# A change to a kernel

A Trainium2 kernel in Tile. Each change is traced through the code before it is run; then its result is given, and at the end why.

## The inputs

From the reference program:

~~~python
D_MODEL = 1024
BATCH = 1
SEQ = 512
DEPTH = 2
N_Q_HEADS = 8
N_KV_HEADS = 2
HEAD_DIM = 64
ATTN_WIDTH = N_Q_HEADS * HEAD_DIM
KV_WIDTH = N_KV_HEADS * HEAD_DIM
WINDOW = 128
ATTN_BLOCK = 128
GMLP_GROUPS = 4
GMLP_GROUP_DIM = 128
GMLP_WIDTH = GMLP_GROUPS * GMLP_GROUP_DIM
CHUNK = 128
SPLITS = (ATTN_WIDTH, KV_WIDTH, KV_WIDTH, ATTN_WIDTH,
          GMLP_WIDTH, GMLP_WIDTH, GMLP_WIDTH, D_MODEL, D_MODEL)
IN_WIDTH = sum(SPLITS)
ALPHA = (2 * DEPTH) ** 0.25
BETA = (8 * DEPTH) ** -0.25
LN_EPS = 1e-5
NSA_HEADS = 8
NSA_GROUPS = 2
NSA_HPG = NSA_HEADS // NSA_GROUPS
CMP_LEN = 32
CMP_STRIDE = 16
CMP_HIDDEN = 256
SEL_BLK = 64
N_SEL = 16
WINDOW_2 = 512
DSA_HEADS = 8
DSA_KV_RANK = 128
IDX_HEADS = 8
IDX_DIM = 64
DSA_TOPK = 256
DIFF_HEADS = 8
DIFF_DIM = 64
D_FF = 4 * D_MODEL
NUM_BUCKETS = 32
MAX_DISTANCE = 128
REL_HEADS = NSA_HEADS + DSA_HEADS
QBLK = 128
N_EVEN = (DEPTH + 1) // 2
N_ODD = DEPTH // 2
ALPHA_2 = (2 * DEPTH) ** 0.25
BETA_2 = (8 * DEPTH) ** -0.25
def setup_inputs(seed=0):
    out = dict(first_inputs(seed))
    for name, value in second_inputs(seed + 1).items():
        if name != "x":
            out[name + "_2"] = value
    return out
def setup_inputs(seed=0):
    import zlib
    import numpy as np
    out = dict(_drawn_inputs(seed))
    spreads = {}
    factors = {'b_in': 8.0,
     'attn_sinks': 8.0,
     'gmlp_ln_g': 8.0,
     'gmlp_ln_b': 8.0,
     'w_spatial': 2.811,
     'b_spatial': 8.0,
     'ada_b_2': 3.633,
     'nsa_pe_k_2': 8.0,
     'nsa_w1_k_2': 3.494,
     'nsa_w2_k_2': 3.588,
     'dsa_kv_norm_2': 8.0,
     'diff_subln_2': 8.0}
    for name, (base, spread) in spreads.items():
        noise = np.random.default_rng([zlib.crc32(name.encode()), seed]).standard_normal(out[name].shape)
        drawn = base * np.exp(spread * noise) if base else spread * noise
        out[name] = __import__('jax').numpy.asarray(drawn.astype(out[name].dtype))
    for name, factor in factors.items():
        out[name] = (out[name] * factor).astype(out[name].dtype)
    return out
~~~

## The kernel

This version passes the check below. Parts that the changes do not touch are left out, as marked.

~~~python
import math
from contextlib import ExitStack
from types import SimpleNamespace
import numpy as np
import concourse.bass as bass
from concourse import mybir
from concourse.masks import make_identity
F32 = mybir.dt.float32
F32R = mybir.dt.float32r
BF16 = mybir.dt.bfloat16
AF = mybir.ActivationFunctionType
ALU = mybir.AluOpType
AX = mybir.AxisListType
PSUM = bass.MemoryType.PSUM
DRAM = bass.MemoryType.DRAM
P = 128
S = 512
NT = S // P
D = 1024
KD = D // P
ALPHA = 4.0 ** 0.25
EPS = 1e-5
NEG = 1e30
def _c(a):
    return np.ascontiguousarray(a)
def fpack(w):
    k, c = w.shape
    return _c(w.reshape(k // P, P, c // P, P).transpose(2, 1, 0, 3).reshape(c // P, P, k))
def bpack(wa, wg):
    def one(w):
        return w.reshape(4, P, -1, P).transpose(2, 1, 0, 3).reshape(-1, P, 512)
    return _c(np.concatenate([one(wa), one(wg)], 2))
def tpack(w, n=512):
    k, c = w.shape
    return _c(w.reshape(k // 256, 2, P, c // n, n).transpose(3, 0, 2, 1, 4).reshape(-1, P, 2 * n))
def cols(v):
    v = v.reshape(-1, P)
    return _c(v.T)
# ... lines 39 to 103 left out
def bucket_table():
    n = np.arange(640) - 127
    nf = np.maximum(n, 1).astype(np.float32)
    large = 16 + (np.log(nf / np.float32(16)) / np.float32(math.log(8)) * np.float32(16)).astype(np.int32)
    b = np.where(n < 16, n, np.minimum(large, 31))
    t = np.zeros((33, 640), np.float32)
    t[:32] = (np.arange(32)[:, None] == b) & (n >= 0)
    t[32] = np.where(n < 0, NEG, 0.0)
    return t
class Ctx:
    def __init__(g, ctx, tc, A):
        nc = tc.nc
        g.tc, g.nc, g.A = tc, nc, A
        pool = lambda name, bufs, **k: ctx.enter_context(tc.tile_pool(name=name, bufs=bufs, **k))
# ... lines 118 to 127 left out
    def psum(g):
        return g.psp.tile([P, 512], F32, tag="ps", name="ps")
    def t2(g, shape=(P, 512), dtype=F32, name="t2"):
        return g.t2p.tile(list(shape), dtype, tag="t2", name=name)
    def k8(g, shape, dtype=F32, name="k8"):
        return g.k8p.tile(list(shape), dtype, tag="k8", name=name)
    def small(g, shape, name, bufs=2):
        return g.sm.tile([P] + list(shape), F32, tag=name, name=name, bufs=bufs)
    def _load(g, j):
        if j < len(g.plan) and j not in g.raws:
            ap, whole = g.plan[j]
            n = ap.shape[-1]
            r = g.rawp.tile([P, 1024], F32, tag="raw", name="raw")
            g.nc.sync.dma_start(r[:, :n], ap)
            g.raws[j] = (r, n, whole)
    def _split(g, j):
        if j < len(g.plan) and j not in g.parts:
            g._load(j)
            r, n, whole = g.raws[j]
            if whole:
                g.parts[j] = r
                return
            t = g.k8([P, 2, 1024], F32R, name="hl")
            g.nc.scalar.copy(t[:, 0, :n], r[:, :n])
            g.nc.vector.tensor_tensor(t[:, 1, :n], r[:, :n], t[:, 0, :n].bitcast(F32), op=ALU.subtract)
            g.parts[j] = t
    def take(g, ap, ahead=2):
        j = g.taken
        want = g.plan[j][0]
        assert (want.tensor.name, want.offset) == (ap.tensor.name, ap.offset), (j, want, ap)
        g.taken += 1
        for i in range(j, j + ahead + 1):
            g._split(i)
        for i in range(j, j + ahead + RAW):
            g._load(i)
        g.raws.pop(j)
        return g.parts.pop(j)
    def spawn(g, gen, rate):
        s = [gen, rate, 0.0]
        g.sides.append(s)
        return s
    def tick(g, cost):
        for s in list(g.sides):
            s[2] = min(s[2] + cost * s[1], 4.0)
            while s[2] > 0:
                c = next(s[0], None)
                if c is None:
                    g.sides.remove(s)
                    break
                if c is BLOCKED:
                    s[2] = 0.0
                    break
                s[2] -= c
    def until(g, s, done):
        while s in g.sides and not done():
            if next(s[0], None) is None:
                g.sides.remove(s)
    def join(g, s, also=0.0):
        while s in g.sides:
            c = next(s[0], None)
            if c is None:
                g.sides.remove(s)
                break
            assert c is not BLOCKED
            if also:
                others = [o for o in g.sides if o is not s]
                keep, g.sides = g.sides, others
                g.tick(c * also)
                g.sides = [o for o in keep if o is s or o in g.sides]
RAW = 4
BLOCKED = "blocked"
MM = 0.216
class Later:
    def __init__(self):
        self.n, self.ev = 0, {}
    def at(self, delay, fn):
        self.ev.setdefault(self.n + delay, []).append((delay, fn))
    def step(self):
        c = 0.05
        todo = self.ev.pop(self.n, [])
        i = 0
        while i < len(todo):
            c += todo[i][1]() or 0.0
            todo += self.ev.pop(self.n, [])
            i += 1
        self.n += 1
        return c
    def run(self, units):
        for u in units:
            if u is BLOCKED:
                yield self.step() if self.ev else BLOCKED
                continue
            self.at(0, lambda: u(self))
            yield self.step()
        while self.ev:
            yield self.step()
def m3(g, out, ah, al, bh, bl, start, stop):
    mm = g.nc.tensor.matmul
    mm(out, ah, bh, start=start, stop=False)
    mm(out, ah, bl, start=False, stop=False)
    mm(out, al, bh, start=False, stop=stop)
def group(g, w, x, kc=KD, base=0, ps=None, cols=slice(0, S), xk=None):
    ps = g.psum() if ps is None else ps
    w4 = w[:, :, base:base + kc * P].rearrange("p a (k m) -> p a k m", k=kc)
    xk = xk or (lambda k: (x[:, 0, k], x[:, 1, k]))
    for k in range(kc):
        xh, xl = xk(k)
        m3(g, ps[:, cols], w4[:, 0, k], w4[:, 1, k], xh[:, cols], xl[:, cols], k == 0, k == kc - 1)
        if k % 2:
            g.tick(6 * MM * (cols.stop - cols.start) / S)
    return ps
def first_groups(g, aps, x, evacs):
    ws = [g.take(ap) for ap in aps]
    pss = [g.psum() for _ in aps]
    for j in range(len(aps)):
        group(g, ws[j], x, ps=pss[j], cols=slice(0, 256))
        if g.pend:
            g.pend.pop(0)()
    while g.pend:
        g.pend.pop(0)()
    for j in range(len(aps)):
        group(g, ws[j], x, ps=pss[j], cols=slice(256, 512))
        evacs[j](pss[j])
def tout(g, w, lhs, evac, n=512, first=0, stride=None, norm=None):
# ... lines 252 to 254 left out
    for h in range(nh):
        last = norm is not None and h == nh - 1
        late = 3 if last else 1
        acc = [g.psum()[:, :n] for _ in range(NT)]
        def step(wt, c, t):
            for k in range(2):
                lh, ll = lhs(t, 2 * c + k)
                m3(g, acc[t], lh, ll, wt[:, 0, k], wt[:, 1, k], 2 * c + k == 0, 2 * c + k == KD - 1)
            g.tick(6 * MM * n / 512)
        def get(c):
            return g.take(w[h * stride + first + c])[:, :, :2 * n].rearrange("p a (k m) -> p a k m", k=2)
# ... lines 266 to 280 left out
def rstd_of(g, var, n=1, mult=None):
    nc = g.nc
    e = g.small([n], "e")
    if mult is None:
        nc.gpsimd.tensor_scalar(e, var, EPS, None, op0=ALU.add)
    else:
        nc.gpsimd.tensor_scalar(e, var, mult, EPS, op0=ALU.mult, op1=ALU.add)
    r = g.small([n], "rs")
    nc.gpsimd.tensor_tensor(r, e, g.mhalf.to_broadcast([P, n]), op=ALU.pow)
    return r
def row(g, dram):
    t = [g.t2(name="row") for _ in range(2)]
    for h in range(2):
        g.nc.sync.dma_start(t[h], dram[h * 512:(h + 1) * 512].partition_broadcast(P))
    return t
class Norm:
    def __init__(n, g, x, cols, grow, brow, out=None):
        n.g, n.x, n.cols, n.grow, n.brow, n.out = g, x, cols, grow, brow, out
        n.st, n.xn = {}, {}
        n.xT = None if out is not None else g.xp.tile([P, 2, KD, S], F32R, tag="xT", name="xT")
    def stats(n, t, h):
        if h == 0:
            n.st[t] = n.g.small([2, 6], "st", bufs=5)
        n.g.nc.vector.bn_stats(n.st[t][:, h], n.x[:, t, h * 512:(h + 1) * 512])
    def start(n, t):
# ... lines 306 to 308 left out
        r = rstd_of(g, mv[:, 1:2])
        nm = g.small([1], "nmr")
        nc.vector.scalar_tensor_tensor(nm, mv[:, 0:1], -1.0, r, op0=ALU.mult, op1=ALU.mult)
        n.xn[t] = [g.t2(name="xn") for _ in range(2)]
        for h in range(2):
            nc.scalar.activation(n.xn[t][h], n.x[:, t, h * 512:(h + 1) * 512], AF.Identity, bias=nm, scale=r)
            if n.out is not None:
                eng = nc.vector
# ... lines 317 to 319 left out
    def features(n, t):
        if n.out is not None:
            return
        g, nc = n.g, n.g.nc
        sc, bc = n.cols
        tok = slice(t * P, (t + 1) * P)
        for h in range(2):
            ps = g.psum()
            full = g.t2(name="full")
            for k in range(4):
                nc.tensor.transpose(ps[:, k * P:(k + 1) * P], n.xn[t][h][:, k * P:(k + 1) * P], g.ident)
            for k in range(4):
                kk = 4 * h + k
                nc.scalar.activation(full[:, k * P:(k + 1) * P], ps[:, k * P:(k + 1) * P], AF.Identity,
                                     bias=bc[:, kk:kk + 1], scale=sc[:, kk:kk + 1])
            f3 = full.rearrange("p (k m) -> p k m", k=4)
            hi, lo = n.xT[:, 0, 4 * h:4 * h + 4, tok], n.xT[:, 1, 4 * h:4 * h + 4, tok]
            nc.vector.tensor_copy(hi, f3)
            nc.vector.tensor_tensor(lo, f3, hi.bitcast(F32), op=ALU.subtract)
    def residual(n):
        if n.out is not None:
            return
        g, nc = n.g, n.g.nc
        for t in range(NT):
            for h in range(2):
                s = slice(h * 512, (h + 1) * 512)
                nc.gpsimd.tensor_tensor(n.xn[t][h], n.xn[t][h], n.grow[h], op=ALU.mult)
                nc.gpsimd.tensor_tensor(n.x[:, t, s], n.xn[t][h], n.brow[h], op=ALU.add)
def ln_rows(g, gd, bd, add=None):
    nc = g.nc
    gr, br = row(g, gd), row(g, bd)
    for h in range(2):
        nc.gpsimd.tensor_scalar(gr[h], gr[h], ALPHA, None, op0=ALU.mult)
        nc.gpsimd.tensor_scalar(br[h], br[h], ALPHA, None, op0=ALU.mult)
    if add is not None:
        a = row(g, add)
        for h in range(2):
            nc.gpsimd.tensor_tensor(br[h], br[h], a[h], op=ALU.add)
    return gr, br
def ln_cols(g, dram):
    t = g.small([2, 8], "lncol")
    g.nc.sync.dma_start(t, dram)
    return t[:, 0], t[:, 1]
def mod_cols(g, gb, sh, sc):
    nc = g.nc
    t = g.small([2, 8], "modc")
    nc.vector.scalar_tensor_tensor(t[:, 0], sc, 1.0, gb[0], op0=ALU.add, op1=ALU.mult)
    nc.vector.scalar_tensor_tensor(t[:, 1], sc, 1.0, gb[1], op0=ALU.add, op1=ALU.mult)
    nc.vector.tensor_tensor(t[:, 1], t[:, 1], sh, op=ALU.add)
    return t[:, 0], t[:, 1]
def softmax(g, ps, w, bias, nm, sm, first=1e25, p=None):
    nc = g.nc
    p = g.t2(name="p")[:, :w] if p is None else p
    nc.vector.tensor_tensor_reduce(out=p, in0=ps, in1=bias, scale=1.0, scalar=first, op0=ALU.add, op1=ALU.min,
                                   accum_out=nm)
    nc.scalar.activation(p, p, AF.Exp, bias=nm, scale=-1.0, accum_out=sm)
    return p
def by_key(g, blocks, act):
    nc = g.nc
    tp = g.psum()
    for b, p in enumerate(blocks):
        nc.tensor.transpose(tp[:, b * P:(b + 1) * P], p, g.ident)
    w = len(blocks) * P
    pT = g.t2(name="pT")
    (nc.scalar.copy if act else nc.vector.tensor_copy)(pT[:, :w], tp[:, :w])
    return pT
def to_features(g, o, hi, lo, col=None):
    nc = g.nc
    ps = g.psum()
    for t in range(NT):
        nc.tensor.transpose(ps[:, t * P:(t + 1) * P], o[:, t], g.ident)
    if col is None:
        nc.scalar.copy(hi, ps)
        nc.vector.tensor_tensor(lo, ps, hi.bitcast(F32), op=ALU.subtract)
    else:
        nc.scalar.activation(hi, ps, AF.Copy, scale=col)
        nc.vector.scalar_tensor_tensor(lo, ps, col, hi.bitcast(F32), op0=ALU.mult, op1=ALU.subtract)
    return 4 * 0.06
def two_parts(g, hi, lo, src):
    g.nc.scalar.copy(hi, src)
    g.nc.vector.tensor_tensor(lo, src, hi.bitcast(F32), op=ALU.subtract)
LOOK = 3
def plan1(A, l):
    wf = A["b1_wf"][l]
    f = lambda *js: [(wf[j], False) for j in js]
    t = lambda w: [(w[j], False) for j in range(w.shape[0])]
    out = f(0, 1, 2, 3, 4, 5) + t(A["b1_wv"][l]) + f(*range(6, 18))
    for c in range(8):
        out += f(18 + 2 * c, 19 + 2 * c) + [(A["b1_wb"][l, c], False)]
    return out + t(A["b1_wo"][l])
def block1_layer(g, l, x, xT, rows, cols):
    nc, A = g.nc, g.A
    wf = A["b1_wf"][l]
    nf = wf.shape[0]
    bcol = g.small([nf], "bcol")
    nc.sync.dma_start(bcol, A["b1_bcol"][l])
    hcol = g.small([nf], "hcol")
    nc.gpsimd.tensor_scalar(hcol, bcol, 0.5, None, op0=ALU.mult)
    brow, gln = row(g, A["b1_brow"][l]), row(g, A["b1_gln"][l])
    sink = g.small([8], "sink")
    nc.sync.dma_start(sink, A["b1_sink"][l].partition_broadcast(P))
    nsink = g.small([8], "nsink")
    nc.gpsimd.tensor_scalar(nsink, sink, -1.0, None, op0=ALU.mult)
    kT, vt = g.t2(name="kT"), g.t2(name="v")
    v = vt.rearrange("p (t c) -> p t c", t=NT)
    q = g.k8([P, 4, S], name="q")
    def ev_k(ps):
        nc.vector.tensor_scalar(kT, ps, bcol[:, 0:1], None, op0=ALU.add)
    def ev_q(c, j):
        return lambda ps: nc.vector.tensor_scalar(q[:, c], ps, bcol[:, j:j + 1], -0.125, op0=ALU.add, op1=ALU.mult)
    first_groups(g, [wf[0], wf[1], wf[2]], xT, [ev_k, ev_q(0, 1), ev_q(1, 2)])
    w = g.take(wf[3]).rearrange("p a (k m) -> p a k m", k=KD)
    ps = g.psum()
    for t in range(NT):
        s = slice(t * P, (t + 1) * P)
        for k in range(KD):
            m3(g, ps[:, s], xT[:, 0, k, s], xT[:, 1, k, s], w[:, 0, k], w[:, 1, k], k == 0, k == KD - 1)
        g.tick(6 * MM)
    nc.vector.tensor_tensor(vt, ps, brow[1], op=ALU.add)
    for c in (2, 3):
        ev_q(c, c + 2)(group(g, g.take(wf[c + 2]), xT))
    vg = g.k8([P, NT, 512], name="vg")
    als = [alibi(g, 0), alibi(g, 1)]
    def ev_vg(t, h, ps):
        nc.vector.tensor_tensor(vg[:, t], ps, brow[0], op=ALU.add)
        nc.scalar.activation(vg[:, t], vg[:, t], AF.Gelu)
    tout(g, A["b1_wv"][l], lambda t, k: (xT[:, 0, k, t * P:(t + 1) * P], xT[:, 1, k, t * P:(t + 1) * P]), ev_vg)
    u = g.k8([P, 4, S], name="u")
    for c in range(4):
        ps = group(g, g.take(wf[6 + c]), xT)
        nc.scalar.activation(u[:, c], ps, AF.Gelu, bias=bcol[:, 6 + c:7 + c])
    y = {}
    attn = g.spawn(Later().run(attend1(g, q, kT, v, sink, nsink, y, als)), 0.45)
    def silu_group(dst, j):
        ps = group(g, g.take(wf[j]), xT)
        th = g.t2(name="th")
        nc.scalar.activation(th, ps, AF.Tanh, bias=hcol[:, j:j + 1], scale=0.5)
        nc.vector.tensor_scalar(dst, ps, bcol[:, j:j + 1], 0.5, op0=ALU.add, op1=ALU.mult)
        nc.vector.scalar_tensor_tensor(dst, th, 1.0, dst, op0=ALU.add, op1=ALU.mult)
    ws = g.t2((P, 4, P), name="ws")
    nc.sync.dma_start(ws, A["b1_ws"][l])
    nc.gpsimd.affine_select(out=ws, in_=ws, pattern=[[0, 4], [1, P]], compare_op=ALU.is_ge, fill=0.0,
                            base=0, channel_multiplier=-1)
    bs = g.t2((P, 4, P), name="bs")
    nc.sync.dma_start(bs.rearrange("p a b -> p (a b)"), A["b1_bs"][l].partition_broadcast(P))
    def vnorm():
        for t in range(NT):
            st = g.small([6], "vst")
            nc.vector.bn_stats(st, vg[:, t])
            mv = g.small([2], "mv")
            nc.vector.bn_aggr(mv, st)
            r = rstd_of(g, mv[:, 1:2])
            nc.vector.tensor_scalar(vg[:, t], vg[:, t], mv[:, 0:1], r, op0=ALU.subtract, op1=ALU.mult)
            nc.gpsimd.tensor_tensor(vg[:, t], vg[:, t], gln[0], op=ALU.mult)
            nc.gpsimd.tensor_tensor(vg[:, t], vg[:, t], gln[1], op=ALU.add)
            yield 1.0
    vn = g.spawn(vnorm(), 0.3)
    za = g.k8([P, 4, S], name="za")
    for c in range(4):
        silu_group(za[:, c], 10 + c)
    zg = g.k8([P, 4, S], name="zg")
    yg = [g.k8([P, 2, 2, S], F32R, name="yg") for _ in range(2)]
    def mix(c):
        nc.gpsimd.tensor_tensor(u[:, c], u[:, c], zg[:, c], op=ALU.mult)
        ps = g.psum()
        for t in range(NT):
            nc.tensor.matmul(ps[:, t * P:(t + 1) * P], vg[:, t, c * P:(c + 1) * P], ws[:, c], start=True, stop=True)
        m = zg[:, c].rearrange("p (t c) -> p t c", t=NT)
        nc.vector.tensor_tensor(m, ps.rearrange("p (t c) -> p t c", t=NT), bs[:, c:c + 1, :].to_broadcast([P, NT, P]), op=ALU.add)
        nc.vector.tensor_tensor(zg[:, c], zg[:, c], u[:, c], op=ALU.mult)
        two_parts(g, yg[c // 2][:, 0, c % 2], yg[c // 2][:, 1, c % 2], zg[:, c])
    for c in range(4):
        silu_group(zg[:, c], 14 + c)
        if c == 0:
            g.join(vn)
        else:
            mix(c - 1)
    g.join(attn)
    mix(3)
    ya = [g.k8([P, 2, 2, S], F32R, name="ya") for _ in range(2)]
    def attn_out(c):
        ps = g.psum()
        for t in range(NT):
            nc.tensor.transpose(ps[:, t * P:(t + 1) * P], y[c][:, t], g.ident)
        nc.vector.tensor_tensor(za[:, c], ps, za[:, c], op=ALU.mult)
        two_parts(g, ya[c // 2][:, 0, c % 2], ya[c // 2][:, 1, c % 2], za[:, c])
    for c in range(3):
        attn_out(c)
    mg = []
    def merge(c, th, w):
        if c % 2 == 0:
            mg.append(g.k8([P, 2, 2, S], F32R, name="mg"))
        for b, yy in enumerate((ya, yg)):
            ps = group(g, w, None, 4, 512 * b, xk=lambda k: (yy[k // 2][:, 0, k % 2], yy[k // 2][:, 1, k % 2]))
            nc.vector.scalar_tensor_tensor(th[b], th[b], 1.0, ps, op0=ALU.add, op1=ALU.mult)
        nc.gpsimd.tensor_tensor(th[0], th[0], th[1], op=ALU.add)
        hi, lo = mg[c // 2][:, 0, c % 2], mg[c // 2][:, 1, c % 2]
        nc.scalar.activation(hi, th[0], AF.Copy, scale=0.5)
        nc.vector.scalar_tensor_tensor(lo, th[0], 0.5, hi.bitcast(F32), op0=ALU.mult, op1=ALU.subtract)
    for c in range(8):
        th = []
        for b in range(2):
            j = 18 + 2 * c + b
            ps = group(g, g.take(wf[j]), xT)
            if c == 0 and b == 0:
                attn_out(3)
            s = g.t2(name="th")
            nc.scalar.activation(s, ps, AF.Tanh, bias=hcol[:, j:j + 1], scale=0.5)
            th.append(s)
        merge(c, th, g.take(A["b1_wb"][l, c]))
    norm = Norm(g, x, cols(), *rows())
    def ev(t, h, ps):
        nc.vector.tensor_tensor(x[:, t, h * 512:(h + 1) * 512], x[:, t, h * 512:(h + 1) * 512], ps, op=ALU.add)
        norm.stats(t, h)
    tout(g, A["b1_wo"][l], lambda t, k: (mg[k // 2][:, 0, k % 2, t * P:(t + 1) * P], mg[k // 2][:, 1, k % 2, t * P:(t + 1) * P]),
         ev, norm=norm)
    return norm.xT
def alibi(g, c):
    nc = g.nc
    al = g.t2((P, 2, 2 * P), name="al")
    for a in range(2):
        nc.sync.dma_start(al[:, a], g.A["c_alibi"])
        nc.gpsimd.tensor_scalar(al[:, a], al[:, a], 2.0 ** -(c + 4 * a + 1), None, op0=ALU.mult)
    return al
def attend1(g, q, kT, v, sink, nsink, y, als):
    nc = g.nc
    for c in range(4):
        if c < 2:
            als.append(alibi(g, c + 2))
        st = SimpleNamespace(nm=g.small([NT, 2], "nm"), sums=g.small([NT, 2], "sums"), pv=g.psum())
        for t in range(NT):
            yield lambda pl: unit1(g, pl, c, t, q, kT, v, sink, nsink, y, als[c], st)
def unit1(g, pl, c, t, q, kT, v, sink, nsink, y, al, st):
    nc = g.nc
    nb = 2 if t else 1
    w = nb * P
    sc = g.psum().rearrange("p (a c) -> p a c", a=2)
    p = g.t2((P, 2, 2 * P), name="p")
    for a in range(2):
        h = c + 4 * a
        r = slice(64 * a, 64 * a + 64)
        nc.tensor.matmul(sc[:, a, :w], q[r, c, t * P:(t + 1) * P], kT[r, (t + 1 - nb) * P:(t + 1) * P],
                         start=True, stop=True)
        softmax(g, sc[:, a, :w], w, al[:, a, 2 * P - w:], st.nm[:, t, a:a + 1], st.sums[:, t, a:a + 1],
                first=nsink[:, h:h + 1], p=p[:, a, :w])
    def s2():
        pT = by_key(g, [p[:, a, b * P:(b + 1) * P] for a in range(2) for b in range(nb)], t % 2)
        pl.at(1, lambda: s3(pT))
        return 2 * nb * 0.06
    def s3(pT):
        for a in range(2):
            for b in range(nb):
                nc.tensor.matmul(st.pv[:, (2 * t + a) * 64:(2 * t + a + 1) * 64],
                                 pT[:, (a * nb + b) * P:(a * nb + b + 1) * P],
                                 v[:, t + 1 - nb + b, a * 64:a * 64 + 64], start=b == 0, stop=b == nb - 1)
        if t == NT - 1:
            es = g.small([NT, 2], "es")
            sk = sink.rearrange("p (a c) -> p c a", a=2)[:, c:c + 1].to_broadcast([P, NT, 2])
            nc.vector.tensor_tensor(es, st.nm, sk, op=ALU.add)
            nc.scalar.activation(es, es, AF.Exp)
            nc.vector.tensor_tensor(es, es, st.sums, op=ALU.add)
            nc.vector.reciprocal(es, es)
            y[c] = g.t2((P, NT, P), name="y")
            nc.vector.tensor_tensor(y[c].rearrange("p t (a d) -> p t a d", a=2),
                                    st.pv.rearrange("p (t a d) -> p t a d", t=NT, a=2),
                                    es.unsqueeze(3).to_broadcast([P, NT, 2, 64]), op=ALU.mult)
        return 2 * nb * 0.11
    pl.at(LOOK, s2)
    return 2 * w * 4 / 2400
def start(g):
    nc, A = g.nc, g.A
    g.ident = g.const.tile([P, P], F32, name="ident")
    make_identity(nc, g.ident)
    g.identb = g.const.tile([P, P], BF16, name="identb")
    nc.gpsimd.tensor_copy(g.identb, g.ident)
    g.mhalf = g.const.tile([P, 1], F32, name="mhalf")
    nc.gpsimd.memset(g.mhalf, -0.5)
    xT = g.xp.tile([P, 2, KD, S], F32R, tag="xT", name="xT")
    for k in range(4):
        raw = g.k8([P, 2, S], name="rawx")
        nc.sync.dma_start(raw, A["xT"][:, 2 * k:2 * k + 2])
        nc.scalar.copy(xT[:, 0, 2 * k:2 * k + 2], raw)
        nc.vector.tensor_tensor(xT[:, 1, 2 * k:2 * k + 2], raw, xT[:, 0, 2 * k:2 * k + 2].bitcast(F32), op=ALU.subtract)
        if k < RAW:
            g._load(k)
    return xT
def residual0(g, x):
    nc, A = g.nc, g.A
    for t in range(NT):
        nc.sync.dma_start(x[:, t], A["x"][:, t])
    b = row(g, A["b1_rows"][0, 0])
    for t in range(NT):
        for h in range(2):
            s = slice(h * 512, (h + 1) * 512)
            nc.gpsimd.tensor_scalar(x[:, t, s], x[:, t, s], ALPHA, None, op0=ALU.mult)
            nc.gpsimd.tensor_tensor(x[:, t, s], x[:, t, s], b[h], op=ALU.add)
def ada_start(g):
    nc, A = g.nc, g.A
    c = g.const.tile([P, 8], F32, name="cact")
    nc.sync.dma_start(c, A["c_col"])
    th = g.const.tile([P, 8], F32, name="cth")
    nc.scalar.activation(th, c, AF.Tanh, scale=0.5)
    nc.vector.tensor_scalar(th, th, 1.0, 0.5, op0=ALU.add, op1=ALU.mult)
    nc.vector.tensor_tensor(c, c, th, op=ALU.mult)
    g.cact = c
    g.ones = g.const.tile([P, 1], F32, name="ones")
    nc.gpsimd.memset(g.ones, 1.0)
    g.adab = g.const.tile([P, 2, 48], F32, name="adab")
    nc.sync.dma_start(g.adab, A["ada_bcol"])
    g.adac = g.const.tile([P, 2, 4, 8], F32, name="adac")
    g.grow = {(l, i): g.dr.tile([1, D], F32, name=f"grow{l}{i}") for l in range(2) for i in range(2)}
def ada(g, l):
    nc, A = g.nc, g.A
    def load(n):
        j, k = divmod(n, KD)
        r = g.t2(name="adar")
        nc.sync.dma_start(r, A["ada_w"][l, k * P:(k + 1) * P, j * 512:(j + 1) * 512])
        return r
    rs = [load(0), load(1)]
    for j in range(12):
        acc = g.t2(name="acc")
        piece, half = j // 2, j % 2
        if piece in (2, 5):
            b = g.t2((1, 512), name="adab")
            nc.sync.dma_start(b, A["ada_b"][l:l + 1, j * 512:(j + 1) * 512])
        for k in range(KD):
            r = rs.pop(0)
            if k == 0:
                nc.vector.tensor_scalar(acc, r, g.cact[:, 0:1], None, op0=ALU.mult)
            else:
                nc.vector.scalar_tensor_tensor(acc, r, g.cact[:, k:k + 1], acc, op0=ALU.mult, op1=ALU.add)
            if j * KD + k + 2 < 12 * KD:
                rs.append(load(j * KD + k + 2))
            yield 1.0
        yield 1.0
        ps = g.psum()
        if piece in (2, 5):
            nc.tensor.matmul(ps[0:1, :], g.ones, acc, start=True, stop=True)
            nc.vector.scalar_tensor_tensor(b, ps[0:1, :], 1.0, b, op0=ALU.add, op1=ALU.add)
            nc.sync.dma_start(g.grow[l, piece // 3][:, half * 512:(half + 1) * 512], b)
        else:
            for m in range(4):
                nc.tensor.matmul(ps[:, m:m + 1], acc[:, m * P:(m + 1) * P], g.ones, start=True, stop=True)
            c = {0: 0, 1: 1, 3: 2, 4: 3}[piece]
            nc.vector.tensor_tensor(g.adac[:, l, c, half * 4:half * 4 + 4], ps[:, 0:4],
                                    g.adab[:, l, piece * 8 + half * 4:piece * 8 + half * 4 + 4], op=ALU.add)
        yield 1.0
def chain(first, done, then):
    yield from first
    done.add(True)
    yield from then
def bias_vectors(g):
    nc, A = g.nc, g.A
    w = g.const.tile([33, 16], F32, name="rb")
    nc.gpsimd.memset(w[32:33], 1.0)
    nc.sync.dma_start(w[0:32], A["rel_bias"])
    nc.vector.tensor_scalar(w[0:32], w[0:32], -1.0, None, op0=ALU.mult)
    g.bvec = g.dr.tile([16, 640], F32, name="bvec")
    for h in range(2):
        oh = g.t2((33, 320), name="oh")
        nc.sync.dma_start(oh, A["c_bucket"][:, h * 320:(h + 1) * 320])
        ps = g.psum()
        nc.tensor.matmul(ps[0:16, 0:320], w, oh, start=True, stop=True)
        s = g.t2((16, 320), name="bvs")
        nc.vector.tensor_copy(s, ps[0:16, 0:320])
        nc.sync.dma_start(g.bvec[:, h * 320:(h + 1) * 320], s)
def bias_tile(g, h):
    t = g.t2(name="bt")
    src = bass.AP(tensor=g.bvec.tensor, offset=g.bvec.offset + h * 640, ap=[[1, P], [1, 512]])
    g.nc.sync.dma_start(t, src)
    return t
def bias_cols(t, first, n, step=1):
    c = t[:, 511 - first:512 - first]
    return bass.AP(tensor=c.tensor, offset=c.offset, ap=[list(c.ap[0]), [-step, n]])
def plan_even(A):
    f = lambda *js: [(A["ev_wf"][j], False) for j in js]
    t = lambda w, whole=False: [(w[j], whole) for j in range(w.shape[0])]
    return (f(0, 1, 2, 3) + t(A["ev_wt"]) + t(A["nsa_w1k"], True) + t(A["nsa_w1v"], True) + f(4, 5, 6, 10, 7, 11, 8, 12, 9, 13, 14, 15, 16)
            + t(A["ev_wo"]))
def by_token(xT):
    return lambda t, k: (xT[:, 0, k, t * P:(t + 1) * P], xT[:, 1, k, t * P:(t + 1) * P])
def even_mixer(g, xT):
    nc, A = g.nc, g.A
    wf = A["ev_wf"]
    vv = g.k8([P, 4, 512], name="vv")
    ks, kw = vv[:, 0], vv[:, 1]
    vs, vw = vv[:, 2].rearrange("p (t c) -> p t c", t=NT), vv[:, 3].rearrange("p (t c) -> p t c", t=NT)
    blocks = {}
    def ev_c(s):
        def ev(ps):
            blocks[s] = blocks_of(g, ps, s)
        return ev
    first_groups(g, [wf[0], wf[1], wf[2]], xT,
                 [lambda ps: nc.scalar.copy(ks, ps), lambda ps: nc.vector.tensor_copy(kw, ps), ev_c("k")])
    ev_c("v")(group(g, g.take(wf[3]), xT))
    ckv = g.t2((P, NT, P), name="ckv")
    gates = g.small([NT, 8, 3], "gates", 1)
    iw = g.small([NT, 8], "iw", 1)
    ss = g.small([NT], "ss")
    def ev(t, h, ps):
        nc.vector.tensor_copy(vs[:, t], ps[:, 0:128])
        nc.scalar.copy(vw[:, t], ps[:, 128:256])
        nc.vector.tensor_copy(ckv[:, t], ps[:, 256:384])
        junk = g.t2(name="junk")
        nc.scalar.activation(junk[:, :P], ps[:, 256:384], AF.Square, accum_out=ss[:, t:t + 1])
        nc.scalar.activation(gates[:, t].rearrange("p h b -> p (h b)"), ps[:, 384:408], AF.Tanh, scale=0.5)
        nc.vector.tensor_scalar(iw[:, t], ps[:, 408:416], 8 ** -0.5 * 64 ** -0.5, None, op0=ALU.mult)
# ... lines 727 to 740 left out
    def q_group(c, j):
        q[c] = g.t2(name="q")
        nc.scalar.mul(q[c], group(g, g.take(wf[j]), xT), -0.125)
    q_group(0, 4)
    ps = g.psum()
    for b in range(2):
        nc.tensor.matmul(ps[:, 0:62], w2k[:, b], hk[:, b], start=b == 0, stop=b == 1)
    nc.vector.tensor_copy(kc[0:64, 0:31], ps[0:64, 0:31])
    nc.scalar.copy(kc[64:128, 0:31], ps[64:128, 31:62])
    ps = g.psum()
    for a in range(2):
        for b in range(2):
            nc.tensor.matmul(ps[0:31, a * 64:a * 64 + 64], hv[:, b, a * 31:a * 31 + 31], w2v[:, b], start=b == 0, stop=b == 1)
    nc.vector.tensor_copy(vc[0:31], ps[0:31, 0:128])
    oT = []
    nsa = g.spawn(Later().run(nsa_units(g, q, ks, kw, vs, vw, kc, vc, gates, oT)), 0.7)
    ik = g.t2(name="ik")
    nc.scalar.copy(ik, group(g, g.take(wf[5]), xT))
    isc = {t: g.t2(name="isc") for t in range(1, NT)}
    idx = [(c, a, t) for c in range(4) for a in range(2) for t in range(1, NT)]
    pend = []
    def idx_unit(iq, c, a, t):
        w = (t + 1) * P
        r = slice(64 * a, 64 * a + 64)
        ps = g.psum()
        nc.tensor.matmul(ps[:, :w], iq[r, t * P:(t + 1) * P], ik[r, :w], start=True, stop=True)
        rel = g.t2(name="rel")
        nc.scalar.activation(rel[:, :w], ps[:, :w], AF.Relu)
        h = 2 * c + a
        if h == 0:
            nc.vector.tensor_scalar(isc[t][:, :w], rel[:, :w], iw[:, t, 0:1], None, op0=ALU.mult)
        else:
            nc.vector.scalar_tensor_tensor(isc[t][:, :w], rel[:, :w], iw[:, t, h:h + 1], isc[t][:, :w],
                                           op0=ALU.mult, op1=ALU.add)
        g.tick(w * 4 / 2400)
    for c in range(4):
        iq = g.t2(name="iq")
        nc.vector.tensor_copy(iq, group(g, g.take(wf[6 + c]), xT))
        for a in range(2):
            for t in range(1, NT):
                idx_unit(iq, c, a, t)
        if c < 3:
            q_group(c + 1, 10 + c)
    for t in range(1, NT):
        nc.gpsimd.affine_select(out=isc[t][:, t * P:(t + 1) * P], in_=isc[t][:, t * P:(t + 1) * P], pattern=[[-1, P]],
                                compare_op=ALU.is_ge, fill=-1e30, base=0, channel_multiplier=1)
    masks = {}
    topk = g.spawn(top_k(g, isc, masks), 1.0)
    wuk, wuv = g.t2(name="wuk"), g.t2(name="wuv")
    nc.sync.dma_start(wuk, A["dsa_wuk"])
    nc.sync.dma_start(wuv, A["dsa_wuv"])
    dq = {}
    def dq_group(c):
        dq[c] = g.t2(name="dq")
        nc.scalar.mul(dq[c], group(g, g.take(wf[13 + c]), xT), -0.125)
    ckT = g.t2(name="ckT")
    ps = g.psum()
    for t in range(NT):
        nc.tensor.transpose(ps[:, t * P:(t + 1) * P], ckv[:, t], g.ident)
    nc.vector.tensor_copy(ckT, ps)
    dq_group(0)
    dk = g.k8([P, 4, S], name="dk")
    for c in range(4):
        ps = g.psum()
        nc.tensor.matmul(ps, wuk[:, c * P:(c + 1) * P], ckT, start=True, stop=True)
        nc.scalar.copy(dk[:, c], ps)
        g.tick(0.85)
    dv = g.k8([P, NT, 512], name="dv")
    for t in range(NT):
        ps = g.psum()
        nc.tensor.matmul(ps, ckT[:, t * P:(t + 1) * P], wuv, start=True, stop=True)
        nc.vector.tensor_copy(dv[:, t], ps)
        g.tick(0.85)
    for c in range(1, 4):
        dq_group(c)
    g.join(nsa, also=1.0)
    g.join(topk)
    dsa = g.spawn(Later().run(dsa_units(g, dq, dk, dv, masks, oT)), 1.0)
    g.join(dsa)
    return oT
def blocks_of(g, ps, s):
    nc = g.nc
    qt = g.k8([P, 2, 16, 64], name="qt")[:, 0]
    for par in range(2):
        for a in range(2):
            src = ps[a * 64:a * 64 + 64, par:par + 1]
            src = bass.AP(tensor=src.tensor, offset=src.offset, ap=[list(src.ap[0]), [2, 16], [16, 31]])
            dst = qt[par * 64:par * 64 + 64, :, a * 31:a * 31 + 31]
            if par:
                nc.scalar.copy(dst, src)
            else:
                nc.vector.tensor_copy(dst, src)
    pe = g.small([16], "pe")
    nc.sync.dma_start(pe, g.A["nsa_pe" + s])
    nc.vector.tensor_copy(qt[:, :, 62], pe)
    return qt
def compress(g, qt, s):
    nc, A = g.nc, g.A
    hid = [g.psum(), g.psum()]
    for c in range(4):
        w1 = g.take(A["nsa_w1" + s][c]).rearrange("p (a b) -> p a b", a=4)
        for j in range(4):
            for b in range(2):
                nc.tensor.matmul(hid[b][:, :63], w1[:, j, b * P:(b + 1) * P], qt[:, 4 * c + j, :63],
                                 start=c + j == 0, stop=c == 3 and j == 3)
    out = g.small([2, 62], "cmp" + s, 1)
    pb = g.small([2], "peb")
    for b in range(2):
        nc.vector.tensor_copy(pb[:, b:b + 1], hid[b][:, 62:63])
        nc.scalar.activation(out[:, b], hid[b][:, :62], AF.Gelu_apprx_tanh, bias=pb[:, b:b + 1])
    return out
def top_k(g, isc, masks):
    nc = g.nc
    for t in range(1, NT):
        w = (t + 1) * P
        acc = isc[t]
        for _ in range(16):
            m8 = g.small([8], "m8")
            nc.vector.max(m8, acc[:, :w])
            nc.vector.match_replace(out=acc[:, :w], in_to_replace=m8, in_values=acc[:, :w], imm_value=-3e38)
            yield 1.2
        masks[t] = g.t2((P, 512), BF16, name="tm")
        nc.vector.tensor_scalar(masks[t][:, :w], acc[:, :w], -2e38, 2.0 ** 100, op0=ALU.is_gt, op1=ALU.mult)
        yield 0.3
def new_part(g, oT):
    oT.append(g.k8([P, 2, 2, S], F32R, name="oT"))
def nsa_units(g, q, ks, kw, vs, vw, kc, vc, gates, oT):
    nc = g.nc
    bts = [[bias_tile(g, 0), bias_tile(g, 4)]]
    for c in range(4):
        while c not in q:
            yield BLOCKED
        if c < 3:
            bts.append([bias_tile(g, c + 1), bias_tile(g, c + 5)])
        if c % 2 == 0:
            new_part(g, oT)
        st = SimpleNamespace(sums=g.small([3, NT, 2], "sums6"), nm=g.small([3, NT, 2], "nm6"), o=g.t2((P, NT, P), name="o"),
                             bt=bts[c], q=q[c], part=(oT[c // 2][:, 0, c % 2], oT[c // 2][:, 1, c % 2]))
        st.gates = gates.rearrange("p t (a c) b -> p b t a c", a=2)[:, :, :, :, c]
        for b in range(3):
            st.pv = pv = g.psum()
            for a in range(2):
                if b == 0:
                    yield lambda pl: cmp_unit(g, pl, st, pv, a, kc, vc)
                else:
                    for t in range(NT):
                        yield lambda pl: nsa_unit(g, pl, st, pv, a, b, t, *((ks, vs) if b == 1 else (kw, vw)))
def nsa_branch(g, pl, st, pv, b):
    nc = g.nc
    s = st.sums[:, b]
    nc.vector.tensor_scalar(s, s, 1e-30, None, op0=ALU.max)
    nc.vector.reciprocal(s, s)
    nc.vector.tensor_tensor(s, s, st.gates[:, b], op=ALU.mult)
    o = st.o if b == 0 else g.t2((P, NT, P), name="ob")
    nc.vector.tensor_tensor(o.rearrange("p t (a d) -> p t a d", a=2), pv.rearrange("p (t a d) -> p t a d", t=NT, a=2),
                            s.unsqueeze(3).to_broadcast([P, NT, 2, 64]), op=ALU.mult)
    if b:
        (nc.gpsimd if b == 1 else nc.vector).tensor_tensor(st.o, st.o, o, op=ALU.add)
    if b == 2:
        pl.at(2, lambda: to_features(g, st.o, *st.part))
def cmp_unit(g, pl, st, pv, a, kc, vc):
    nc = g.nc
    r = slice(64 * a, 64 * a + 64)
    ps = g.psum()
    p = g.t2((P, NT, P), name="p")
    for t in range(NT):
        n = 8 * t + 7
        nc.tensor.matmul(ps[:, t * 32:t * 32 + n], st.q[r, t * P:(t + 1) * P], kc[r, :n], start=True, stop=True)
        softmax(g, ps[:, t * 32:t * 32 + n], n, bias_cols(st.bt[a], 415 - 128 * t, n, 16), st.nm[:, 0, t, a:a + 1],
                st.sums[:, 0, t, a:a + 1], p=p[:, t, :n])
    def s2():
        tp = g.psum()
        pT = g.t2(name="pT")
        for t in range(NT):
            n = 8 * t + 7
            nc.tensor.transpose(tp[:n, t * P:(t + 1) * P], p[:, t, :n], g.ident)
            nc.vector.tensor_copy(pT[:n, t * P:(t + 1) * P], tp[:n, t * P:(t + 1) * P])
        pl.at(1, lambda: s3(pT))
        return 4 * 0.06
    def s3(pT):
        for t in range(NT):
            n = 8 * t + 7
            nc.tensor.matmul(pv[:, (2 * t + a) * 64:(2 * t + a + 1) * 64], pT[:n, t * P:(t + 1) * P],
                             vc[:n, a * 64:a * 64 + 64], start=True, stop=True)
        if a == 1:
            nsa_branch(g, pl, st, pv, 0)
        return 4 * 0.11
    pl.at(LOOK, s2)
    return 4 * 0.1
def nsa_unit(g, pl, st, pv, a, b, t, k, v):
    nc = g.nc
    r = slice(64 * a, 64 * a + 64)
    w = (t + 1) * P
    ps = g.psum()
    nc.tensor.matmul(ps[:, :w], st.q[r, t * P:(t + 1) * P], k[r, :w], start=True, stop=True)
    p = softmax(g, ps[:, :w], w, bias_cols(st.bt[a], 512 - w, w), st.nm[:, b, t, a:a + 1], st.sums[:, b, t, a:a + 1])
    def s2():
        pT = by_key(g, [p[:, n * P:(n + 1) * P] for n in range(t + 1)], b == 1)
        pl.at(1, lambda: s3(pT))
        return (t + 1) * 0.06
    def s3(pT):
        for n in range(t + 1):
            nc.tensor.matmul(pv[:, (2 * t + a) * 64:(2 * t + a + 1) * 64], pT[:, n * P:(n + 1) * P],
                             v[:, n, a * 64:a * 64 + 64], start=n == 0, stop=n == t)
        if a == 1 and t == NT - 1:
            nsa_branch(g, pl, st, pv, b)
        return (t + 1) * 0.11
    pl.at(LOOK, s2)
    return w * 4 / 2400
def dsa_units(g, q, k, v, masks, oT):
    nc = g.nc
    bts = [[bias_tile(g, 8), bias_tile(g, 9)]]
    for c in range(4):
        if c < 3:
            bts.append([bias_tile(g, 8 + 2 * (c + 1) + a) for a in range(2)])
        if c % 2 == 0:
            new_part(g, oT)
        st = SimpleNamespace(sums=g.small([NT, 2], "sums"), nm=g.small([NT, 2], "nm"), pv=g.psum(), bt=bts[c], q=q[c],
                             k=k[:, c], part=(oT[2 + c // 2][:, 0, c % 2], oT[2 + c // 2][:, 1, c % 2]))
        for a in range(2):
            for t in range(NT):
                yield lambda pl: dsa_unit(g, pl, st, c, a, t, v, masks)
def dsa_unit(g, pl, st, c, a, t, v, masks):
    nc = g.nc
    r = slice(64 * a, 64 * a + 64)
    w = (t + 1) * P
    h = 2 * c + a
    ps = g.psum()
    nc.tensor.matmul(ps[:, :w], st.q[r, t * P:(t + 1) * P], st.k[r, :w], start=True, stop=t == 0)
    if t:
        nc.tensor.matmul(ps[:, :w], g.identb, masks[t][:, :w], start=False, stop=True)
    p = softmax(g, ps[:, :w], w, bias_cols(st.bt[a], 512 - w, w), st.nm[:, t, a:a + 1], st.sums[:, t, a:a + 1])
    def s2():
        pT = by_key(g, [p[:, n * P:(n + 1) * P] for n in range(t + 1)], t % 2)
        pl.at(1, lambda: s3(pT))
        return (t + 1) * 0.06
    def s3(pT):
        for n in range(t + 1):
            nc.tensor.matmul(st.pv[:, (2 * t + a) * 64:(2 * t + a + 1) * 64], pT[:, n * P:(n + 1) * P],
                             v[:, n, h * 64:h * 64 + 64], start=n == 0, stop=n == t)
        if a == 1 and t == NT - 1:
            s = st.sums
            nc.vector.tensor_scalar(s, s, 1e-30, None, op0=ALU.max)
            nc.vector.reciprocal(s, s)
            o = g.t2((P, NT, P), name="o")
            nc.vector.tensor_tensor(o.rearrange("p t (a d) -> p t a d", a=2),
                                    st.pv.rearrange("p (t a d) -> p t a d", t=NT, a=2),
                                    s.unsqueeze(3).to_broadcast([P, NT, 2, 64]), op=ALU.mult)
            pl.at(2, lambda: to_features(g, o, *st.part))
        return (t + 1) * 0.11
    pl.at(LOOK, s2)
    return w * 4 / 2400 + 0.1
LAMBDA_INIT = 0.8 - 0.6 * math.exp(-0.3 * 1)
def plan_odd(A):
    f = lambda *js: [(A["od_wf"][j], False) for j in js]
    t = lambda w: [(w[j], False) for j in range(w.shape[0])]
    return f(0, 1, 2) + t(A["od_wv"]) + f(*range(3, 16)) + t(A["od_wo"])
def odd_mixer(g, xT):
    nc, A = g.nc, g.A
    wf = A["od_wf"]
    lam = g.t2((P, 4, 64), name="lam")
    nc.sync.dma_start(lam.rearrange("p a b -> p (a b)"), A["diff_lam"].partition_broadcast(P))
    l4 = lam.rearrange("p (a b) c -> p a b c", a=2)
    nc.vector.tensor_tensor(l4[:, :, 0], l4[:, :, 0], l4[:, :, 1], op=ALU.mult)
    ls = g.small([2], "ls")
    nc.vector.tensor_reduce(ls, l4[:, :, 0], axis=AX.X, op=ALU.add)
    nc.scalar.activation(ls, ls, AF.Exp)
    nlam = g.small([1], "nlam", 1)
    nc.vector.tensor_tensor(nlam, ls[:, 1:2], ls[:, 0:1], op=ALU.subtract)
    nc.vector.tensor_scalar(nlam, nlam, -LAMBDA_INIT, None, op0=ALU.add)
    sub = g.small([1], "sub", 1)
    nc.sync.dma_start(sub, A["diff_subln"])
    nc.vector.tensor_scalar(sub, sub, 1.0 - LAMBDA_INIT, None, op0=ALU.mult)
    q, k = {}, {}
    def ev_q(h):
        def ev(ps):
            q[h] = g.t2(name="q")
            nc.scalar.mul(q[h], ps, -0.125)
        return ev
    def ev_k(h):
        def ev(ps):
            k[h] = g.t2(name="k")
            nc.vector.tensor_copy(k[h], ps)
        return ev
    first_groups(g, [wf[0], wf[1], wf[2]], xT, [ev_q(0), ev_k(0), ev_q(1)])
    v = [g.k8([P, NT, 512], name="v") for _ in range(2)]
    def ev(t, h, ps):
        (nc.scalar.copy if t % 2 else nc.vector.tensor_copy)(v[h][:, t], ps)
    tout(g, A["od_wv"], by_token(xT), ev)
    oT = []
    diff = g.spawn(Later().run(diff_units(g, q, k, v, nlam, sub, oT)), 0.85)
    for j in range(3, 16):
        (ev_k if j % 2 else ev_q)(j // 2)(group(g, g.take(wf[j]), xT))
    g.join(diff)
    return oT
def diff_units(g, q, k, v, nlam, sub, oT):
    bts = [[bias_tile(g, 0), bias_tile(g, 1)]]
    for h in range(8):
        while h not in k:
            yield BLOCKED
        if h < 7:
            bts.append([bias_tile(g, 2 * h + 2 + m) for m in range(2)])
        if h % 2 == 0:
            new_part(g, oT)
        st = SimpleNamespace(sums=g.small([NT, 2], "sums"), nm=g.small([NT, 2], "nm"), ss=g.small([NT], "ss"), pv=g.psum(),
                             bt=bts[h], q=q[h], k=k[h], part=(oT[h // 2][:, 0, h % 2], oT[h // 2][:, 1, h % 2]))
        for t in range(NT):
            yield lambda pl: diff_unit(g, pl, st, h, t, v[h // 4], nlam, sub)
def diff_unit(g, pl, st, h, t, v, nlam, sub):
    nc = g.nc
    w = (t + 1) * P
    p = []
    for m in range(2):
        r = slice(64 * m, 64 * m + 64)
        ps = g.psum()
        nc.tensor.matmul(ps[:, :w], st.q[r, t * P:(t + 1) * P], st.k[r, :w], start=True, stop=True)
        p.append(softmax(g, ps[:, :w], w, bias_cols(st.bt[m], 512 - w, w), st.nm[:, t, m:m + 1], st.sums[:, t, m:m + 1]))
    def s1():
        s = st.sums[:, t]
        nc.vector.reciprocal(s, s)
        nc.vector.tensor_tensor(s[:, 1:2], s[:, 1:2], nlam, op=ALU.mult)
        nc.scalar.activation(p[1], p[1], AF.Copy, scale=s[:, 1:2])
        nc.vector.scalar_tensor_tensor(p[0], p[0], s[:, 0:1], p[1], op0=ALU.mult, op1=ALU.add)
    def s2():
        pT = by_key(g, [p[0][:, n * P:(n + 1) * P] for n in range(t + 1)], True)
        pl.at(1, lambda: s3(pT))
        return (t + 1) * 0.06
    def s3(pT):
        for n in range(t + 1):
            nc.tensor.matmul(st.pv[:, t * P:(t + 1) * P], pT[:, n * P:(n + 1) * P], v[:, n, (h % 4) * P:(h % 4 + 1) * P],
                             start=n == 0, stop=n == t)
        junk = g.t2(name="junk")
        nc.scalar.activation(junk[:, :P], st.pv[:, t * P:(t + 1) * P], AF.Square, accum_out=st.ss[:, t:t + 1])
        if t == NT - 1:
            rs = rstd_of(g, st.ss, NT, 1.0 / 128)
            o = g.t2((P, NT, P), name="o")
            nc.vector.tensor_tensor(o, st.pv.rearrange("p (t d) -> p t d", t=NT), rs.unsqueeze(2).to_broadcast([P, NT, P]), op=ALU.mult)
            pl.at(2, lambda: to_features(g, o, *st.part, sub))
        return (t + 1) * 0.22
# ... lines 1080 to 1082 left out
def mixer_out(g, wname, oT, x, l, cols, rows):
# ... lines 1084 to 1086 left out
    def ev(t, h, ps):
        s = slice(h * 512, (h + 1) * 512)
        tmp = g.t2(name="tmp")
        nc.vector.tensor_tensor(tmp, ps, g1[h], op=ALU.mult)
        nc.vector.tensor_tensor(x[:, t, s], x[:, t, s], tmp, op=ALU.add)
        norm.stats(t, h)
# ... lines 1093 to 1095 left out
def plan_mlp(A, l):
    out = []
    for qr in range(4):
        out += [(A["mlp_w1"][l, 8 * qr + f], False) for f in range(8)]
        out += [(A["mlp_w2"][l, 16 * h + 4 * qr + c], False) for h in range(2) for c in range(4)]
    return out
def mlp(g, l, x, xT, cols, rows, out=None):
# ... lines 1103 to 1105 left out
    for qr in range(4):
        hid = []
        def ev_h(f):
            def ev(ps):
                if f % 2 == 0:
                    hid.append(g.k8([P, 2, 2, S], F32R, name="hid"))
                r = g.t2(name="r")
                nc.scalar.activation(r, ps, AF.Relu)
                nc.vector.tensor_tensor(r, r, r, op=ALU.mult)
                two_parts(g, hid[f // 2][:, 0, f % 2], hid[f // 2][:, 1, f % 2], r)
            return ev
# ... lines 1117 to 1123 left out
        def ev(t, h, ps):
            s = slice(h * 512, (h + 1) * 512)
            tmp = g.t2(name="tmp")
            nc.vector.tensor_tensor(tmp, ps, g2[h], op=ALU.mult)
            (nc.vector if norm else nc.gpsimd).tensor_tensor(x[:, t, s], x[:, t, s], tmp, op=ALU.add)
            if norm:
                norm.stats(t, h)
# ... lines 1131 to 1133 left out
def program(tc, A, out):
    with ExitStack() as ctx:
# ... lines 1136 to 1139 left out
        x = g.xp.tile([P, NT, D], F32, tag="x", name="x")
        ada_start(g)
        def first_cols():
            return ln_cols(g, A["b1_lncol"][0])
        def rows0():
            return ln_rows(g, A["b1_rows"][0, 1], A["b1_rows"][0, 2], A["b1_rows"][1, 0])
# ... lines 1146 to 1149 left out
        def cols1():
            g.until(mod, lambda: done)
            return mod_cols(g, ln_cols(g, A["b1_lncol"][1]), g.adac[:, 0, 0], g.adac[:, 0, 1])
# ... lines 1153 to 1160 left out
                def cols3():
                    g.join(mod)
                    return mod_cols(g, ln_cols(g, A["b2_lncol"][0, 1]), g.adac[:, 1, 0], g.adac[:, 1, 1])
# ... lines 1164 to 1166 left out
def kernel(**inputs):
    import concourse.bacc as bacc
    import concourse.tile as tile
    from concourse.bass_utils import run_bass_kernel_spmd
    arrays = layout({n: np.asarray(a) for n, a in inputs.items()})
    nc = bacc.Bacc("TRN2", target_bir_lowering=False, num_devices=1)
    A = {n: nc.dram_tensor(f"in_{n}", a.shape, F32, kind="ExternalInput").ap() for n, a in arrays.items()}
    out = nc.dram_tensor("out", (S, D), F32, kind="ExternalOutput").ap()
    with tile.TileContext(nc) as tc:
        program(tc, A, out)
    r = run_bass_kernel_spmd(nc, [{f"in_{n}": a for n, a in arrays.items()}], core_ids=[0])
    return np.asarray(r.results[0]["out"]).reshape(1, S, D)
~~~

## The check

Each version is built for the chip and then run in the instruction-level simulator with its race detector on. The run must end, and the outputs must be finite and agree with the reference within bounds. A version can fail by a data race, a semaphore race, a deadlock, NaN or inf, wrong values, a read of memory that it has not written, or a refusal by the build. The simulator fills memory that was never written with NaN and refuses most reads of bytes that still belong to an earlier tile. Tile gives a tile its slot at its first write; tiles of one tag take their slots in the order in which the code first writes them, while other ready work may be reordered; a deadlock over slots is found when the kernel is built.

## Change 1, to the kernel above

~~~diff
--- before.py
+++ after.py
@@ -553,14 +553,15 @@
     nc = g.nc
     nb = 2 if t else 1
     w = nb * P
-    sc = g.psum().rearrange("p (a c) -> p a c", a=2)
+    sc = [g.psum()[:, :w] for _ in range(2)]
     p = g.t2((P, 2, 2 * P), name="p")
     for a in range(2):
+        r = slice(64 * a, 64 * a + 64)
+        nc.tensor.matmul(sc[a], q[r, c, t * P:(t + 1) * P], kT[r, (t + 1 - nb) * P:(t + 1) * P],
+                         start=True, stop=True)
+    for a in range(2):
         h = c + 4 * a
-        r = slice(64 * a, 64 * a + 64)
-        nc.tensor.matmul(sc[:, a, :w], q[r, c, t * P:(t + 1) * P], kT[r, (t + 1 - nb) * P:(t + 1) * P],
-                         start=True, stop=True)
-        softmax(g, sc[:, a, :w], w, al[:, a, 2 * P - w:], st.nm[:, t, a:a + 1], st.sums[:, t, a:a + 1],
+        softmax(g, sc[a], w, al[:, a, 2 * P - w:], st.nm[:, t, a:a + 1], st.sums[:, t, a:a + 1],
                 first=nsink[:, h:h + 1], p=p[:, a, :w])
     def s2():
         pT = by_key(g, [p[:, a, b * P:(b + 1) * P] for a in range(2) for b in range(nb)], t % 2)
@@ -906,6 +907,8 @@
     for t in range(NT):
         n = 8 * t + 7
         nc.tensor.matmul(ps[:, t * 32:t * 32 + n], st.q[r, t * P:(t + 1) * P], kc[r, :n], start=True, stop=True)
+    for t in range(NT):
+        n = 8 * t + 7
         softmax(g, ps[:, t * 32:t * 32 + n], n, bias_cols(st.bt[a], 415 - 128 * t, n, 16), st.nm[:, 0, t, a:a + 1],
                 st.sums[:, 0, t, a:a + 1], p=p[:, t, :n])
     def s2():
@@ -914,6 +917,8 @@
         for t in range(NT):
             n = 8 * t + 7
             nc.tensor.transpose(tp[:n, t * P:(t + 1) * P], p[:, t, :n], g.ident)
+        for t in range(NT):
+            n = 8 * t + 7
             nc.vector.tensor_copy(pT[:n, t * P:(t + 1) * P], tp[:n, t * P:(t + 1) * P])
         pl.at(1, lambda: s3(pT))
         return 4 * 0.06
~~~

### Trace

1. The hunks.
 - unit1, first hunk: `sc` goes from one PSUM tile viewed `[P, 2, 256]` to a list of two tiles of tag "ps", each sliced `[:, :w]`. Both score matmuls now precede both `softmax` calls; `r` moves to the first loop, `h` stays in the second.
 - cmp_unit, second hunk: four score matmuls into one `ps` bank come first, then four `softmax` calls. `n` is computed in both loops.
 - cmp_unit `s2`, third hunk: four transposes into `tp` come first, then four `tensor_copy` reads into `pT`.

2. unit1 shapes. At t=0, nb=1 and w=128: `sc[0]` is `[128, 128]`. The stationary operand is `q[0:64, c, 0:128]` and the moving one `kT[0:64, 0:128]`, giving 128 x 128. At t=1, w=256 and `kT[r, 0:256]` gives 128 x 256. At t=3, `kT[r, 256:512]` gives 128 x 256. Each output is at most 1 KiB of a 2 KiB bank. `softmax` receives `sc[a]`, `[128, w]`, the shape of the old `sc[:, a, :w]`, and the bias `al[:, a, 2 * P - w:]` is also w wide. Its only PSUM tensor input is `in0`; the other is SBUF. Nothing unwritten is read, since each matmul writes exactly the w columns read.

3. Do the two matmuls, now adjacent, collide? Rows 0-63 and 64-127 are different row tiles, which the PE may run at once. The Trainium skill's PSUM page says that different row tiles must not write one bank at the same time, and queue order alone does not prevent it. Here `[g.psum()[:, :w] for _ in range(2)]` gives each row tile its own tile, and `psum` allocates `[P, 512]` F32, one full bank. Both are live until their `softmax` reads, so the banks are distinct. DVE reading bank `sc[0]` while PE writes `sc[1]` also touches different banks. Closed by that allocation line.

4. Do two score tiles exhaust the slots? The "ps" count lies in the left-out part of `__init__`. However, `acc = [g.psum()[:, :n] for _ in range(NT)]` in `tout` keeps four accumulators, and the visible `step` interleaves a tick, so four are supported if all four are accumulated together; the loop that orders them is left out. The need in unit1 is counted directly. `attend1` runs from `tick` inside `group`: one bank for the group's `ps`, one for `st.pv`, two for `sc`, total four. `s2` needs one `tp`, released by its copy.

5. Can `pv` for the next c add a fifth? Unit n schedules `s2` at +3 and `s3` one later. For c=0, t=3 is step 3, so its `s3` falls at step 7, which also reads `st.pv` into `y[c]`. For c=1, t=0 is step 4 and its `s3`, the first write of the new `pv`, is at step 8. Thus the old `pv` has its last reader earlier in the code. While unit t=0 of c=1 runs, only the old `pv` is held.

6. Could a cycle form? Each earlier score tile is released by its `tensor_tensor_reduce`, which needs no later PSUM slot. `p` and the `nm`/`sums` tiles are first written in the same order as before. `mix` evacuates its tile without a tick, and `ada` matmuls and evacuates in one step. The eight banks of trn2 exceed four. An actual pool of fewer than four cannot be excluded from printed lines alone, but it is improbable given `tout`.

7. cmp_unit scores. For a=1, t=0..3: n = 7, 15, 23, 31, columns 0-6, 32-46, 64-86, 96-126 of one bank. All use `r` = 64:128, one row tile, so the different-row-tile hazard is absent and the matmuls complete in program order. Does the later `start=True` damage earlier results? The PSUM page says it clears bits over the bank, not data, and no matmul adds afterwards. Each `softmax` reads exactly its columns. Closed by disjoint columns and `start=True, stop=True`.

8. cmp `s2`. Transposes at t=0..3 write `tp[:7, 0:128]`, `tp[:15, 128:256]`, `tp[:23, 256:384]`, `tp[:31, 384:512]`, fp32, each contracting all 128 partitions: the same row tile. Copies read the same ranges, with `n` recomputed in the second loop. `pl.at(1, ...)` still follows the copies, and `s3` reads `pT[:n, ...]`, all written. DVE waits for the PE by Tile's same-bank dependency.

9. Forecast: no fault is found. The riskiest access is the adjacent row-tile pair in unit1, closed by one bank for each; the residual doubt is the unseen pool size. The run should match the reference.

Verdict before the run: it passes the check (chance of passing: 95 in 100).

### Result

The version passed the check.

## Why change 1 passed

A near version failed with a data race:

~~~text
PsumBankConflict: PSUM bank conflict (core 0): PE WRITE(ps_898) and the earlier PE WRITE(ps_898) both use PSUM bank 7, partitions 0-31, and nothing orders them: the earlier instruction is PE instruction #499 and engine PE is only synchronized with PE instructions through #464. PSUM collision: two Tensor Engine matmuls from different row tiles (stationary operands at SBUF partitions 0 and 64, tiling mode 64x128) write the same PSUM bank quadrant (partitions 0-127 and 0-127) without ordering. The PE array runs different row tiles of one tiling mode concurrently; on trn2 this is NRT error 1004 (PSUM_COLLISION) at 4 or more fp32 columns per matmul and silently wrong sums at 1-2 columns.
[cut]
~~~

From that version to this one:

~~~diff
--- before.py
+++ after.py
@@ -554,13 +554,13 @@
     nb = 2 if t else 1
     w = nb * P
-    sc = g.psum().rearrange("p (a c) -> p a c", a=2)
+    sc = [g.psum()[:, :w] for _ in range(2)]
     p = g.t2((P, 2, 2 * P), name="p")
     for a in range(2):
         r = slice(64 * a, 64 * a + 64)
-        nc.tensor.matmul(sc[:, a, :w], q[r, c, t * P:(t + 1) * P], kT[r, (t + 1 - nb) * P:(t + 1) * P],
+        nc.tensor.matmul(sc[a], q[r, c, t * P:(t + 1) * P], kT[r, (t + 1 - nb) * P:(t + 1) * P],
                          start=True, stop=True)
     for a in range(2):
         h = c + 4 * a
-        softmax(g, sc[:, a, :w], w, al[:, a, 2 * P - w:], st.nm[:, t, a:a + 1], st.sums[:, t, a:a + 1],
+        softmax(g, sc[a], w, al[:, a, 2 * P - w:], st.nm[:, t, a:a + 1], st.sums[:, t, a:a + 1],
                 first=nsink[:, h:h + 1], p=p[:, a, :w])
     def s2():
~~~

The riskiest place is the adjacent pair in `unit1`: `q[r, c, ...]` and `kT[r, ...]` start at SBUF partition 0 for a=0 and 64 for a=1, so the two matmuls lie in different row tiles. The rule, in the PSUM skill page and in the message, is that different row tiles of one tiling mode must not write one PSUM bank quadrant at once; TensorE queue order does not prevent it.

`sc = [g.psum()[:, :w] for _ in range(2)]` keeps it right: `psum` allocates `[P, 512]` F32, a full 2 KiB bank, and both tiles stay live until their `softmax` reads.

The near version kept `sc = g.psum().rearrange("p (a c) -> p a c", a=2)`, so both matmuls wrote halves of one tile. The message gives ps_898, bank 7, stationary operands at partitions 0 and 64, mode 64x128, and the earlier write as PE instruction #499, with PE synchronized only through #464. Source names are not in it, but only the printed lines differ and with them changed the version passes, so the pair is this one.

The original kernel had one bank too, but `softmax` for a=0 stood between the matmuls. Its VectorE read of that bank waited for the first matmul, and Tile made the second wait for the read.

In `cmp_unit` one call uses one `r`, and the transposes contract all 128 partitions, so neither reordered loop mixes row tiles.

The trace in hindsight. The forecast was right, and by the real cause: step 3 decided it, naming the row-tile rule and closing it with one bank per tile. The recounts hold: 256 fp32 columns are 1 KiB, the columns in step 7 are 0-6, 32-46, 64-86 and 96-126, and `s3` falls at steps 7 and 8. Steps 4 and 6 rested partly on the left-out `__init__` for the number of "ps" slots and on `tout` as a hint; the pass settles that the build found no slot deadlock. Chip execution of either version is not run.

To carry over. When matmuls on operands at partitions 0 and 64 are moved next to each other by lifting out the read between them, check that each writes its own PSUM bank, because that read's wait may have been their only ordering.
